# A change to a kernel

A Trainium2 kernel in Tile for eight cores. Each change is traced through the code before it is run; then its result is given, and at the end why.

## The inputs

From the reference program:

~~~python
D_MODEL = 2048
BATCH = 1
SEQ = 512
DEPTH = 1
N_MIXERS = 2
GRID_W = 64
N_HEADS = 16
HEAD_DIM = D_MODEL // N_HEADS
WIN_H_MAX = 8
WIN_W = 16
CONV_WIDTH = 31
D_FF = 4 * D_MODEL
N_CONV_LAYERS = (DEPTH + N_MIXERS - 1) // N_MIXERS
N_NA_LAYERS = DEPTH // N_MIXERS
NORM_EPS = 1e-5
kernel_name = "hybrid_conformer_natten_encoder"
_drawn_inputs = setup_float32
def setup_float32(seed: int = 0) -> dict:
    key = jax.random.key(0)
    ks = jax.random.split(key, 24)
    def nrm(k, shape, scale):
        return jax.random.normal(k, shape, jnp.float32) * scale
    d = D_MODEL
    return {
        "x": nrm(ks[0], (BATCH, SEQ, d), 1.0),
        "norm_mix_g": 1.0 + nrm(ks[1], (DEPTH, d), 0.02),
        "norm_ffn_g": 1.0 + nrm(ks[2], (DEPTH, d), 0.02),
        "final_norm_g": 1.0 + nrm(ks[3], (d,), 0.02),
        "conv_w_pw1": nrm(ks[4], (N_CONV_LAYERS, d, 2 * d), d ** -0.5),
        "conv_b_pw1": nrm(ks[5], (N_CONV_LAYERS, 2 * d), 0.02),
        "conv_w_dw": nrm(ks[6], (N_CONV_LAYERS, CONV_WIDTH, d), CONV_WIDTH ** -0.5),
        "conv_b_dw": nrm(ks[7], (N_CONV_LAYERS, d), 0.02),
        "conv_ln_g": 1.0 + nrm(ks[8], (N_CONV_LAYERS, d), 0.02),
        "conv_ln_b": nrm(ks[9], (N_CONV_LAYERS, d), 0.02),
        "conv_w_pw2": nrm(ks[10], (N_CONV_LAYERS, d, d), d ** -0.5),
        "conv_b_pw2": nrm(ks[11], (N_CONV_LAYERS, d), 0.02),
        "na_w_qkv": nrm(ks[12], (N_NA_LAYERS, d, 3 * d), d ** -0.5),
        "na_b_qkv": nrm(ks[13], (N_NA_LAYERS, 3 * d), 0.02),
        "na_rpb": nrm(ks[14], (N_NA_LAYERS, N_HEADS, 2 * WIN_H_MAX - 1, 2 * WIN_W - 1), 0.1),
        "na_w_o": nrm(ks[15], (N_NA_LAYERS, d, d), d ** -0.5),
        "na_b_o": nrm(ks[16], (N_NA_LAYERS, d), 0.02),
        "ffn_w_up": nrm(ks[17], (DEPTH, d, D_FF), d ** -0.5),
        "ffn_w_down": nrm(ks[18], (DEPTH, D_FF, d), D_FF ** -0.5),
    }
def setup_float32(seed=0):
    import zlib
    import numpy as np
    out = dict(_drawn_inputs(seed))
    spreads = {}
    factors = {'norm_mix_g': 4.394,
     'norm_ffn_g': 3.32,
     'final_norm_g': 8.683,
     'conv_b_pw1': 4.394,
     'conv_ln_g': 4.199,
     'conv_ln_b': 4.88,
     'conv_b_pw2': 3.203,
     'conv_b_dw': 7.13}
    for name, (base, spread) in spreads.items():
        noise = np.random.default_rng([zlib.crc32(name.encode()), seed]).standard_normal(out[name].shape)
        drawn = base * np.exp(spread * noise) if base else spread * noise
        out[name] = __import__('jax').numpy.asarray(drawn.astype(out[name].dtype))
    for name, factor in factors.items():
        out[name] = (out[name] * factor).astype(out[name].dtype)
    return out
def setup_inputs():
    return {k: jnp.asarray(v).astype(jnp.bfloat16) for k, v in setup_float32(0).items()}
~~~

## The kernel

This version passes the check below.

~~~python
from contextlib import ExitStack
import concourse.bass as bass
from concourse import masks, mybir
BF = mybir.dt.bfloat16
F32 = mybir.dt.float32
I32 = mybir.dt.int32
ALU = mybir.AluOpType
ACT = mybir.ActivationFunctionType
ENG = mybir.EngineType
AX = mybir.AxisListType
R8 = ("core_a", "core_b", "hbm")
G8 = [list(range(8))]
T, D, FF = 512, 2048, 8192
EPS = 1e-5
MAGIC = float(0x5F3759DF)
LO, NT = (0, 240), (240, 272)
SBLK = ((0, 112), (0, 128, 144))
def input_shard_spec():
    return {
        "x": (None, None, R8),
        "norm_mix_g": (None, R8),
        "conv_w_dw": (None, None, R8),
        "conv_b_dw": (None, R8),
        "conv_ln_g": (None, R8),
        "conv_ln_b": (None, R8),
        "conv_w_pw2": (None, None, R8),
        "conv_b_pw2": (None, R8),
        "norm_ffn_g": (None, R8),
        "final_norm_g": (R8,),
        "ffn_w_up": (None, None, R8),
        "ffn_w_down": (None, None, R8),
    }
def kernel(tc, ins, outs):
    nc = tc.nc
    V, S, P, TE, SP = nc.vector, nc.scalar, nc.gpsimd, nc.tensor, nc.sync
    out = outs[0][0]
    x = ins["x"][0]
    sync_dep = mybir.DependencyInfo(mybir.DependencyClass.Sync, mybir.DependencyReason.DATA)
    def gate(dma, inst):
        tc.add_manual_dep(dma.ins, inst.ins.name, sync_dep, reason="paces a weights load")
    def rsqrt(pool, v, n, tag, scale=1.0, bias=0.0):
        hx = pool.tile([128, n], F32, name=f"hx_{tag}")
        y = pool.tile([128, n], F32, name=f"y_{tag}")
        t = pool.tile([128, n], F32, name=f"t_{tag}")
        if scale == 1.0 and bias == 0.0:
            z = v
        else:
            zt = pool.tile([128, n], F32, name=f"z_{tag}")
            z = zt[:]
            V.tensor_scalar(out=z, in0=v, scalar1=scale, scalar2=bias, op0=ALU.mult, op1=ALU.add)
        V.tensor_scalar(out=y[:].bitcast(I32), in0=z.bitcast(I32), scalar1=-0.5, scalar2=MAGIC, op0=ALU.mult, op1=ALU.add)
        V.tensor_scalar(out=hx[:], in0=v, scalar1=0.5 * scale, scalar2=0.5 * bias, op0=ALU.mult, op1=ALU.add)
        yb = pool.tile([128, n], BF, name=f"yb_{tag}")
        for o in (y, yb):
            V.tensor_tensor(out=t[:], in0=y[:], in1=y[:], op=ALU.mult)
            V.tensor_tensor(out=t[:], in0=t[:], in1=hx[:], op=ALU.mult)
            V.scalar_tensor_tensor(out=o[:], in0=t[:], scalar=1.5, in1=y[:], op0=ALU.subtract, op1=ALU.mult)
        return yb
    es = ExitStack()
    with es:
        per = es.enter_context(tc.sbuf_pool(name="per", bufs=1))
        wk = es.enter_context(tc.sbuf_pool(name="wk", bufs=2))
        psm = es.enter_context(tc.psum_pool(name="psm", bufs=4))
        pst = es.enter_context(tc.psum_pool(name="pst", bufs=2))
        psc = es.enter_context(tc.psum_pool(name="psc", bufs=2))
        up = [per.tile([128, 16, 256], BF, name=f"up{j}") for j in range(4)]
        dn = [per.tile([128, 8, 2, 256], BF, name=f"dn{j}") for j in range(4)]
        h_all = [[per.tile([128, 8, NT[h]], BF, name=f"ha{h}{c}") for c in range(2)] for h in range(2)]
        ss_all = per.tile([128, 8, 4], F32, name="ssa")
        hnat = per.tile([128, 4, 256], BF, name="hnat")
        r2sq = per.tile([128, 4], F32, name="r2sq")
        gfin = per.tile([128, 256], BF, name="gfin")
        ident = per.tile([128, 128], BF, name="ident")
        s_all = [None, [per.tile([128, 8, NT[1]], BF, name=f"sa1{c}") for c in range(2)]]
        st_all = [per.tile([128, 8, 2, 2 * len(SBLK[h])], F32, name=f"sta{h}") for h in range(2)]
        pw2 = per.tile([128, 16, 256], BF, name="pw2")
        xTr = per.tile([128, 2, 512], BF, name="xTr")
        xTbg = per.tile([128, 2, 512], BF, name="xTbg")
        hb = per.tile([128, 2, 512], BF, name="hb")
        ones1 = per.tile([128, 1], BF, name="ones1")
        prm = per.tile([128, 16], F32, name="prm")
        bg5 = per.tile([128, 2], F32, name="bg5")
        bpg = per.tile([128, 2], F32, name="bpg")
        y = [per.tile([128, 2, NT[h]], BF, name=f"y{h}") for h in range(2)]
        sq = [per.tile([128, 2, NT[h]], BF, name=f"sq{h}") for h in range(2)]
        early = tc.sbuf_pool(name="early", bufs=1)
        ep = early.__enter__()
        s_all[0] = [ep.tile([128, 8, NT[0]], BF, name=f"sa0{c}") for c in range(2)]
        xs = [ep.tile([128, 2, 256], BF, name=f"xs{h}") for h in range(2)]
        xT = [[ep.tile([128, 8, 256], BF, name=f"xT{h}{c}") for c in range(2)] for h in range(2)]
        xg = [[ep.tile([128, 256], BF, name=f"xg{h}{c}") for c in range(2)] for h in range(2)]
        ssx_all = ep.tile([128, 8, 4], F32, name="ssxa")
        rB = ep.tile([128, 512], F32, name="rB")
        w1 = [ep.tile([128, 8, 2, 256], BF, name=f"w1_{c}") for c in range(2)]
        MD = [ep.tile([128, 32, 64], BF, name=f"MD{c}") for c in range(4)]
        U = ep.tile([128, 2, 2, 272], BF, name="U")
        wz = ep.tile([128, 512], BF, name="wz")
        grow = ep.tile([2, 128], BF, name="grow")
        prows = ep.tile([16, 128], BF, name="prows")
        wrow = ep.tile([62, 2, 64], BF, name="wrow")
        gm = ep.tile([128, 2], F32, name="gm")
        man = tc.manual_schedule(engines={ENG.PE, ENG.DVE, ENG.Activation, ENG.SP, ENG.Pool})
        man.__enter__()
        SP.dma_start(out=xs[0][:], in_=x[0:256, :].rearrange("(b p) d -> p b d", p=128))
        pid = SP.partition_id()
        c0 = pid * 256
        S.dma_start(out=grow[:], in_=ins["norm_mix_g"][0].rearrange("(c f) -> c f", f=128))
        S.dma_start(out=xs[1][:], in_=x[256:512, :].rearrange("(b p) d -> p b d", p=128))
        masks.make_identity(nc, ident[:])
        wdv = ins["conv_w_dw"][0].rearrange("t (c j f) -> (t c) j f", c=2, j=2)
        def load_param(e, i):
            nm = ("conv_ln_g", "conv_ln_b", "conv_b_pw2", "norm_ffn_g")[i]
            e.dma_start(out=prows[4 + 2 * i:6 + 2 * i, :], in_=ins[nm][0].rearrange("(c f) -> c f", f=128))
        V.memset(wz[:], 0.0)
        warm = wk.tile([128, 1], F32, name="warm")
        V.memset(warm[:], 0.0)
        S.activation(warm[:], warm[:], ACT.Silu)
        V.memset(U[:], 0.0)
        Tt = ep.tile([128, 2, 2, 32], BF, name="Tt")
        V.memset(Tt[:], 0.0)
        V.memset(ones1[:], 1.0)
        i64 = ep.tile([128, 64], BF, name="i64")
        V.tensor_tensor(out=i64[:], in0=ident[:, 0:64], in1=ident[:, 64:128], op=ALU.add)
        w1v = ins["conv_w_pw1"][0].rearrange("(r c p) (g n) -> p c r g n", c=2, p=128, g=2)
        def load_w1(c, rr, g, after=None):
            d = SP.dma_start(out=w1[c][:, 4 * rr:4 * rr + 4, g, :], in_=w1v[:, c, 4 * rr:4 * rr + 4, g, bass.ds(c0, 256)])
            if after is not None:
                gate(d, after)
        load_w1(0, 0, 1)
        load_w1(0, 0, 0)
        b1 = ins["conv_b_pw1"][0].rearrange("(g n) -> g n", g=2)
        pw2v = ins["conv_w_pw2"][0].rearrange("(k p) n -> p k n", p=128)
        upv = ins["ffn_w_up"][0].rearrange("(k p) n -> p k n", p=128)
        dnv = ins["ffn_w_down"][0].rearrange("(r m p) n -> p r m n", p=128, m=8)
        pieces = []
        for q in range(4):
            ks = slice(4 * q, 4 * q + 4)
            pieces.append((pw2[:, ks, :], pw2v[:, ks, :]))
        for j in range(4):
            for q in range(4):
                ks = slice(4 * q, 4 * q + 4)
                pieces.append((up[j][:, ks, :], upv[:, ks, 256 * j:256 * j + 256]))
        for j in range(4):
            for m in range(2):
                for q in range(2):
                    rs = slice(4 * q, 4 * q + 4)
                    pieces.append((dn[j][:, rs, m, :], dnv[:, rs, 2 * j + m, :]))
        pieces.append((gfin[:], ins["final_norm_g"][:].unsqueeze(0).to_broadcast([128, 256])))
        def feed(after, n=1):
            for _ in range(min(n, len(pieces))):
                o, i = pieces.pop(0)
                gate(SP.dma_start(out=o, in_=i), after)
        pace = {"on": False, "cols": 0}
        def tick(inst, n):
            if pace["on"]:
                pace["cols"] += n
                if pace["cols"] >= 1400:
                    pace["cols"] = 0
                    feed(inst)
        b_a, b_g, ln_g, ln_b, b_p2, g_f = (prm[:, 2 * a:2 * a + 2] for a in range(6))
        b_dw = prm[:, 12:16]
        def warm_pe(n):
            wp = psc.tile([128, 512], F32, name="bc")
            for i in range(n):
                TE.matmul(wp[:], wz[:, 0:128], wz[:], start=(i == 0), stop=(i == n - 1))
        def mix_gain():
            pp = pst.tile([128, 2], BF, name="tr")
            TE.transpose(pp[:], grow[:], ident[0:2, 0:2])
            V.tensor_copy(gm[:], pp[:])
        def params():
            pp = pst.tile([128, 16], BF, name="tr")
            TE.transpose(pp[:], prows[:], ident[0:16, 0:16])
            S.copy(prm[:], pp[:])
            S.activation(bg5[:], pp[:, 2:4], ACT.Copy, scale=0.5)
        def taps():
            pw = psc.tile([64, 2, 62], F32, name="bc")
            for j in range(2):
                TE.matmul(pw[:, j, :], wrow[:, j, :], ident[0:62, 0:62], start=True, stop=True)
            for q in range(2):
                V.tensor_scalar(
                    out=Tt[64 * q:64 * q + 64, :, :, 1 - q:32 - q].rearrange("p c j t -> p j t c"),
                    in0=pw[:].rearrange("p j (t c) -> p j t c", c=2),
                    scalar1=0.5, scalar2=None, op0=ALU.mult)
        def tap_matrix(cj, e, lo=0, hi=32):
            e.tensor_tensor(
                out=MD[cj][:, lo:hi, :], in0=i64[:].unsqueeze(1).to_broadcast([128, hi - lo, 64]),
                in1=Tt[:, cj // 2, cj % 2, lo:hi].unsqueeze(2).to_broadcast([128, hi - lo, 64]), op=ALU.mult)
        def x_half(h, between=None):
            tp = pst.tile([128, 2, 256], BF, name="tr")
            for c in range(2):
                if c == 1 and between is not None:
                    between()
                for b in range(2):
                    TE.transpose(tp[:, c, 128 * b:128 * b + 128], xs[h][:, b, 128 * c:128 * c + 128], ident[:])
            return tp
        def x_half_out(h, tp):
            first = None
            for c in range(2):
                for t in ((0, 128), (128, 256)) if (h, c) == (0, 0) else ((0, 256),):
                    ts = slice(*t)
                    l = V.tensor_scalar(out=xg[h][c][:, ts], in0=tp[:, c, ts], scalar1=gm[:, c:c + 1], scalar2=None, op0=ALU.mult)
                    first = first or l
            S.copy(xTr[:, :, 256 * h:256 * h + 256], tp[:])
            return first
        def send(cc, sem, dst, src):
            inc = cc.remote_dma_broadcast_einops(dst, src, remote_sem=sem, repeat="R p f -> S p R f")
            cc.wait_inc(sem, inc, acquire=[dst])
        def x_stats(h):
            for b in range(2):
                scr = wk.tile([128, 256], BF, name="scr2", bufs=1)
                S.activation(scr[:], xs[h][:, b, :], ACT.Square, accum_out=ssx[:, 2 * h + b:2 * h + b + 1])
        def x_scale():
            v = wk.tile([128, 4], F32, name="xv")
            V.tensor_reduce(out=v[:], in_=ssx_all[:].rearrange("p r s -> p s r"), axis=AX.X, op=ALU.add)
            return rsqrt(wk, v[:], 4, "x", 1.0 / D, EPS)
        def x_scale_rows(r):
            bt = psc.tile([128, 512], F32, name="bc")
            for b in range(4):
                TE.matmul(bt[:, 128 * b:128 * b + 128], r[:, b:b + 1].to_broadcast([128, 128]), ident[:], start=True, stop=True)
            S.copy(rB[:], bt[:])
        def proj_mm(a, h, g, co, c, first, last, rr=None, ts=slice(0, 256)):
            ps = a[2 * co + 1 - g]
            for r in (range(8) if rr is None else range(4 * rr, 4 * rr + 4)):
                l = TE.matmul(ps[:, ts], w1[c][:, r, g, co * 128:co * 128 + 128], xT[h][c][:, r, ts],
                              start=(first and r == 0 and ts.start == 0), stop=(last and r == 7))
                tick(l, 256)
        def glu_gate(a, h, co):
            gp = a[2 * co]
            rb = rB[:, 256 * h:256 * h + 256]
            tg = wk.tile([128, 256], F32, name="tg")
            V.tensor_tensor(out=tg[:], in0=gp[:], in1=rb, op=ALU.mult)
            S.activation(tg[:], tg[:], ACT.Tanh, bias=bg5[:, co:co + 1], scale=0.5)
            return tg
        def glu_a(a, h, co):
            ap = a[2 * co + 1]
            rb = rB[:, 256 * h:256 * h + 256]
            ar = wk.tile([128, 256], F32, name="ar")
            V.tensor_tensor(out=ar[:], in0=ap[:], in1=rb, op=ALU.mult)
            V.tensor_scalar(out=ar[:], in0=ar[:], scalar1=b_a[:, co:co + 1], scalar2=None, op0=ALU.add)
            return ar
        def glu_u(ar, h, co, th, js=(0, 1)):
            i0 = 8 + h * 128
            for j in js:
                for q in range(2):
                    V.scalar_tensor_tensor(
                        out=U[64 * q:64 * q + 64, co, j, i0:i0 + 128], in0=th[64 * j:64 * j + 64, q:256:2], scalar=1.0,
                        in1=ar[64 * j:64 * j + 64, q:256:2], op0=ALU.add, op1=ALU.mult)
        def glu_out(a, h, co, th):
            glu_u(glu_a(a, h, co), h, co, th)
        def conv_mm(h, c):
            n = NT[h] // 2 + 1
            cv = [psm.tile([128, n], F32, name="mm"), psc.tile([128, n], F32, name="bc")]
            for j in range(2):
                cj = 2 * c + j
                for d in range(16):
                    o = LO[h] // 2 + d
                    last = TE.matmul(cv[j][:], MD[cj][:, 2 * d:2 * d + 2, :], U[:, c, j, o:o + n], start=(d == 0), stop=(d == 15))
                    tick(last, n)
            return cv
        def conv_out(h, c, cv):
            n = NT[h] // 2
            for j in range(2):
                js = slice(64 * j, 64 * j + 64)
                for p in range(2):
                    ps = slice(64 * p, 64 * p + 64)
                    o = y[h][js, c, p * n:p * n + n]
                    i = cv[j][ps, p:p + n]
                    b = b_dw[ps, 2 * c + j:2 * c + j + 1]
                    if j == 0:
                        V.tensor_scalar(out=o, in0=i, scalar1=b, scalar2=None, op0=ALU.add)
                    else:
                        S.activation(o, i, ACT.Identity, bias=b)
                V.tensor_tensor(out=sq[h][js, c, :], in0=y[h][js, c, :], in1=y[h][js, c, :], op=ALU.mult)
        def stats(h, cc, sem):
            nb = len(SBLK[h])
            sp_ = pst.tile([128, 2, 2 * nb], F32, name="tr")
            for c in range(2):
                for i, src in enumerate((y[h], sq[h])):
                    for b, t0 in enumerate(SBLK[h]):
                        l = TE.matmul(sp_[:, c, nb * i + b:nb * i + b + 1], src[:, c, t0:t0 + 128], ones1[:], start=True, stop=True)
            ss = wk.tile([128, 2, 2 * nb], F32, name=f"stl{h}")
            V.tensor_scalar(out=ss[:], in0=sp_[:], scalar1=1.0 / D, scalar2=None, op0=ALU.mult)
            inc = cc.remote_dma_broadcast_einops(st_all[h][:], ss[:], remote_sem=sem, repeat="R p c f -> S p R c f")
            cc.wait_inc(sem, inc, acquire=[st_all[h][:]])
            return l
        def ln_stats(h):
            nb = len(SBLK[h])
            e = wk.tile([128, 2 * nb], F32, name=f"lnE{h}")
            first = V.tensor_reduce(out=e[:], in_=st_all[h][:].rearrange("p r c s -> p s (r c)"), axis=AX.X, op=ALU.add)
            v = wk.tile([128, nb], F32, name=f"lnV{h}")
            V.tensor_tensor(out=v[:], in0=e[:, 0:nb], in1=e[:, 0:nb], op=ALU.mult)
            V.tensor_tensor(out=v[:], in0=e[:, nb:2 * nb], in1=v[:], op=ALU.subtract)
            V.tensor_scalar(out=v[:], in0=v[:], scalar1=0.0, scalar2=EPS, op0=ALU.max, op1=ALU.add)
            r = rsqrt(wk, v[:], nb, f"ln{h}")
            mr = wk.tile([128, nb], BF, name=f"lnM{h}")
            V.tensor_tensor(out=mr[:], in0=e[:, 0:nb], in1=r[:], op=ALU.mult)
            return r, mr
        def ln_apply(h, r, mr, cc, sems, between=None):
            bc = []
            for src in (r, mr):
                bt = psc.tile([128, 272], F32, name="bc")
                for b, t0 in enumerate(SBLK[h]):
                    k = max(0, 128 * b - t0)
                    TE.matmul(bt[:, t0 + k:t0 + 128], src[:, b:b + 1].to_broadcast([128, 128]), ident[:, k:128],
                              start=True, stop=True)
                bc.append(bt)
            for c in range(2):
                t1 = wk.tile([128, NT[h]], F32, name="t1")
                V.tensor_tensor(out=t1[:], in0=y[h][:, c, :], in1=bc[0][:, 0:NT[h]], op=ALU.mult)
                V.tensor_tensor(out=t1[:], in0=t1[:], in1=bc[1][:, 0:NT[h]], op=ALU.subtract)
                sl = wk.tile([128, NT[h]], BF, name="sl")
                S.activation(sl[:], t1[:], ACT.Silu, bias=ln_b[:, c:c + 1], scale=ln_g[:, c:c + 1])
                send(cc, sems[c], s_all[h][c][:], sl[:])
                if between is not None:
                    between(c)
        def pw2_mm(h):
            ps = [psm.tile([128, NT[h]], F32, name="mm") for _ in range(2)]
            for c in range(2):
                for m in range(2):
                    for r in range(8):
                        l = TE.matmul(ps[m][:], pw2[:, 2 * r + c, 128 * m:128 * m + 128], s_all[h][c][:, r, :],
                                      start=(c == 0 and r == 0), stop=(c == 1 and r == 7))
                        tick(l, NT[h])
                if c == 0:
                    pace["on"] = False
            return ps
        def pw2_out(h, ps, cc, sems):
            lo, hi = LO[h], LO[h] + NT[h]
            for m in range(2):
                hg = wk.tile([128, NT[h]], BF, name="hg")
                V.scalar_tensor_tensor(out=hg[:].rearrange("d (n p) -> d n p", p=2), in0=ps[m][:].rearrange("d (p n) -> d n p", p=2), scalar=g_f[:, m:m + 1], in1=xTbg[:, m, lo:hi].rearrange("d (n p) -> d n p", p=2),
                                       op0=ALU.mult, op1=ALU.add)
                send(cc, sems[m], h_all[h][m][:], hg[:])
            for m in range(2):
                V.scalar_tensor_tensor(out=hb[:, m, lo:hi].rearrange("d (n p) -> d n p", p=2), in0=ps[m][:].rearrange("d (p n) -> d n p", p=2), scalar=b_p2[:, m:m + 1], in1=xTr[:, m, lo:hi].rearrange("d (n p) -> d n p", p=2),
                                       op0=ALU.add, op1=ALU.add)
        def h_natural(b, ssl):
            tp = pst.tile([128, 256], BF, name="tr")
            for m in range(2):
                TE.transpose(tp[:, 128 * m:128 * m + 128], hb[:, m, 128 * b:128 * b + 128], ident[:])
            V.tensor_copy(hnat[:, b, :], tp[:])
            scr = wk.tile([128, 256], BF, name="scr2", bufs=1)
            S.activation(scr[:], tp[:], ACT.Square, accum_out=ssl[:, b:b + 1])
        def x_residual():
            V.tensor_tensor(out=bpg[:], in0=b_p2, in1=g_f, op=ALU.mult)
            for m in range(2):
                S.activation(xTbg[:, m, :], xTr[:, m, :], ACT.Identity, bias=bpg[:, m:m + 1], scale=g_f[:, m:m + 1])
        def up_mm(h, m, c, ps):
            for r in range(8):
                l = TE.matmul(ps[:], up[m // 2][:, 2 * r + c, 128 * (m % 2):128 * (m % 2) + 128], h_all[h][c][:, r, :],
                              start=(c == 0 and r == 0), stop=(c == 1 and r == 7))
            return l
        def up_out(h, ps):
            rl = wk.tile([128, NT[h]], BF, name="rl")
            S.activation(rl[:], ps[:], ACT.Relu)
            fs = wk.tile([128, NT[h]], BF, name="fs", bufs=4)
            V.tensor_tensor(out=fs[:], in0=rl[:], in1=rl[:], op=ALU.mult)
            return fs
        def up_tile(h):
            return psm.tile([128, NT[h]], F32, name="mm")
        ssx = wk.tile([128, 4], F32, name="ssx")
        with tc.collective(replica_groups=G8, sems=12, stream="a",
                           shared_outs=[t[:] for hh in xT for t in hh] + [t[:] for t in s_all[0] + h_all[0]]
                           + [t[:] for t in st_all] + [ssx_all[:]]) as cc:
            sm = cc.sems
            P.dma_start(out=wrow[:], in_=wdv)
            for i in range(2):
                load_param(P, i)
            warm_pe(4)
            tp0 = x_half(0, mix_gain)
            x_stats(0)
            load_param(S, 3)
            load_param(S, 2)
            S.dma_start(out=prows[12:16, :].rearrange("a (q f) -> a q f", q=2),
                        in_=ins["conv_b_dw"].rearrange("o (c f) -> (o c) f", f=64).unsqueeze(1).to_broadcast([4, 2, 64]))
            l = x_half_out(0, tp0)
            for rr, g in ((1, 1), (1, 0)):
                load_w1(0, rr, g, l)
            for g in range(2):
                SP.dma_start(out=prows[2 * g:2 * g + 2, :], in_=b1[g, bass.ds(c0, 256)].rearrange("(c f) -> c f", f=128))
            for rr in range(2):
                for g in (1, 0):
                    load_w1(1, rr, g)
            send(cc, sm[0], xT[0][0][:, :, 0:128], xg[0][0][:, 0:128])
            send(cc, sm[11], xT[0][0][:, :, 128:256], xg[0][0][:, 128:256])
            x_stats(1)
            send(cc, sm[2], ssx_all[:], ssx[:])
            send(cc, sm[1], xT[0][1][:], xg[0][1][:])
            tp1 = x_half(1)
            warm_pe(7)
            a = [psm.tile([128, 256], F32, name="mm") for _ in range(4)]
            c0_blocks = [(rr, blk) for rr in range(2) for blk in range(2)]
            def c0_block(rr, blk):
                for g in (1, 0):
                    for co in range(2):
                        proj_mm(a, 0, g, co, 0, True, False, rr, slice(128 * blk, 128 * blk + 128))
            c0_block(*c0_blocks[0])
            taps()
            tap_matrix(1, P)
            r = x_scale()
            x_half_out(1, tp1)
            tap_matrix(0, V)
            send(cc, sm[3], xT[1][0][:], xg[1][0][:])
            send(cc, sm[4], xT[1][1][:], xg[1][1][:])
            tap_matrix(2, P)
            tap_matrix(3, V, 0, 16)
            tap_matrix(3, P, 16, 32)
            for rr, blk in c0_blocks[1:]:
                c0_block(rr, blk)
            x_scale_rows(r)
            params()
            for co, rr, g in ((0, 0, 1), (1, 0, 1), (0, 0, 0), (0, 1, 1), (1, 0, 0), (0, 1, 0), (1, 1, 1), (1, 1, 0)):
                proj_mm(a, 0, g, co, 1, False, True, rr)
                pace["on"] = pace["on"] or (co, rr, g) == (0, 1, 0)
            g10 = pst.tile([128, 256], F32, name="tr")
            glu_out(a, 0, 0, glu_gate(a, 0, 0))
            a1 = [g10, None, None, None]
            pace["on"] = True
            proj_mm(a1, 1, 1, 0, 0, True, False)
            cv0 = conv_mm(0, 0)
            pace["on"] = False
            glu_out(a, 0, 1, glu_gate(a, 0, 1))
            conv_out(0, 0, cv0)
            cv1 = conv_mm(0, 1)
            conv_out(0, 1, cv1)
            a = [g10] + [psm.tile([128, 256], F32, name="mm") for _ in range(3)]
            proj_mm(a, 1, 1, 0, 1, False, True)
            stats(0, cc, sm[5])
            pace["on"], pace["cols"] = True, 1400
            x_residual()
            th = glu_gate(a, 1, 0)
            for c in range(2):
                proj_mm(a, 1, 0, 0, c, c == 0, c == 1)
            r, mr = ln_stats(0)
            proj_mm(a, 1, 1, 1, 0, True, False)
            proj_mm(a, 1, 1, 1, 1, False, True, 0)
            ar = glu_a(a, 1, 0)
            ln_apply(0, r, mr, cc, sm[6:8], lambda c: glu_u(ar, 1, 0, th, (c,)))
            proj_mm(a, 1, 1, 1, 1, False, True, 1)
            th = glu_gate(a, 1, 1)
            pace["on"] = False
            for c in range(2):
                proj_mm(a, 1, 0, 1, c, c == 0, c == 1)
            glu_out(a, 1, 1, th)
            cv0 = conv_mm(1, 0)
            conv_out(1, 0, cv0)
            pace["on"], pace["cols"] = True, 1400
            ps = pw2_mm(0)
            pw2_out(0, ps, cc, sm[8:10])
            pace["on"] = True
            cv1 = conv_mm(1, 1)
            conv_out(1, 1, cv1)
            pace["on"] = False
            ups = [up_tile(0), up_tile(0)]
            up_mm(0, 0, 0, ups[0])
            up_mm(0, 1, 0, ups[1])
            feed(stats(1, cc, sm[10]))
        early.__exit__(None, None, None)
        fpool = es.enter_context(tc.sbuf_pool(name="fpool", bufs=1))
        f = [fpool.tile([128, 8, 512], BF, name=f"f{m}") for m in range(8)]
        fin = [up[b][:].rearrange("p k n -> p (k n)")[:, 0:2064].bitcast(F32).rearrange("p (r f) -> p r f", r=8) for b in range(4)]
        with tc.collective(replica_groups=G8, sems=9, stream="b",
                           shared_outs=[t[:] for t in f] + [ss_all[:]]
                           + [t[:] for t in s_all[1] + h_all[1]]) as cc:
            sm = cc.sems
            fwait = [[] for _ in range(4)]
            def send_f(h, m, fs):
                dst = f[m][:, :, LO[h]:LO[h] + NT[h]]
                k = 0 if h == 0 else max(1, m - 4)
                fwait[k].append((cc.remote_dma_broadcast_einops(dst, fs[:], remote_sem=sm[k], repeat="R p f -> S p R f"), dst))
                if m in ((7,) if h == 0 else (5, 6, 7)):
                    cc.wait_inc(sm[k], sum(i for i, _ in fwait[k]), acquire=[d for _, d in fwait[k]])
            for m in range(8):
                if m < 2:
                    u = ups[m]
                else:
                    u = up_tile(0)
                    up_mm(0, m, 0, u)
                if m == 3:
                    ln_apply(1, r, mr, cc, sm[5:7])
                l = up_mm(0, m, 1, u)
                send_f(0, m, up_out(0, u))
                if m not in (0, 2, 3, 5):
                    feed(l, 1 + (m == 7))
                if m == 0:
                    r, mr = ln_stats(1)
                if m == 5:
                    ps = pw2_mm(1)
                    pw2_out(1, ps, cc, sm[7:9])
            ssl = wk.tile([128, 4], F32, name="ssl")
            ups = [up_tile(1), up_tile(1)]
            for m in range(2):
                up_mm(1, m, 0, ups[m])
            for m in range(8):
                if m < 2:
                    u = ups[m]
                else:
                    u = up_tile(1)
                    up_mm(1, m, 0, u)
                l = up_mm(1, m, 1, u)
                send_f(1, m, up_out(1, u))
                feed(l, 1 if m < 6 else len(pieces))
                if m < 4:
                    h_natural(m, ssl)
                if m == 3:
                    send(cc, sm[4], ss_all[:], ssl[:])
            V.tensor_reduce(out=r2sq[:], in_=ss_all[:].rearrange("p r s -> p s r"), axis=AX.X, op=ALU.add)
            V.tensor_scalar(out=r2sq[:], in0=r2sq[:], scalar1=1.0 / D, scalar2=EPS, op0=ALU.mult, op1=ALU.add)
            V.reciprocal(r2sq[:], r2sq[:])
        epst = wk.tile([128, 1], F32, name="epst")
        V.memset(epst[:], EPS)
        root = wk.tile([128, 1], F32, name="root")
        S.activation(root[:], epst[:], ACT.Sqrt)
        fin3 = up[3][:].rearrange("p k n -> p (k n)")[:, 0:2048].bitcast(F32).rearrange("p (r f) -> p r f", r=8)
        sf3 = per.tile([128, 8, 2], F32, name="sf3")
        with tc.collective(replica_groups=G8, sems=6, stream="a", shared_outs=fin[0:3] + [fin3, sf3[:]]) as cc:
            sm = cc.sems
            def inv_rms(ss):
                sf = wk.tile([128, 1], F32, name="sf")
                V.tensor_reduce(out=sf[:], in_=ss, axis=AX.X, op=ALU.add)
                rt = wk.tile([128, 1], F32, name="rt")
                S.activation(rt[:], sf[:], ACT.Sqrt, bias=epst[:, 0:1], scale=1.0 / D)
                rf = wk.tile([128, 1], F32, name="rf")
                V.reciprocal(rf[:], rt[:])
                return rf
            def down(ps, b, lo, hi, ms=range(8)):
                for m in ms:
                    for r in range(8):
                        TE.matmul(ps[:], f[m][:, r, 128 * b:128 * b + 128], dn[m // 2][:, r, m % 2, lo:hi],
                                  start=(m == 0 and r == 0), stop=(m == 7 and r == 7))
            d01 = [psm.tile([128, 256], F32, name="mm") for _ in range(2)]
            down(d01[0], 0, 0, 256, range(6))
            down(d01[1], 1, 0, 256, range(2))
            for b in range(3):
                if b < 2:
                    ps = d01[b]
                    down(ps, b, 0, 256, range(2 if b else 6, 8))
                else:
                    ps = psm.tile([128, 256], F32, name="mm")
                    down(ps, b, 0, 256)
                h2 = wk.tile([128, 256], F32, name="h2")
                V.scalar_tensor_tensor(out=h2[:], in0=ps[:], scalar=r2sq[:, b:b + 1], in1=hnat[:, b, :],
                                       op0=ALU.mult, op1=ALU.add)
                msg = wk.tile([128, 129], F32, name="msg")
                scr = wk.tile([128, 256], BF, name="scr2", bufs=1)
                S.activation(scr[:], h2[:], ACT.Square, accum_out=msg[:, 128:129])
                V.tensor_tensor(out=msg[:, 0:128].bitcast(BF), in0=h2[:], in1=gfin[:], op=ALU.mult)
                send(cc, sm[b], fin[b], msg[:])
                rf = inv_rms(fin[b][:, :, 128:129].rearrange("p r s -> p s r"))
                ot = wk.tile([128, 8, 256], BF, name="scr")
                ov = out[128 * b:128 * b + 128, :].rearrange("p (r f) -> p r f", r=8)
                for i in range(2):
                    rs = slice(4 * i, 4 * i + 4)
                    V.tensor_scalar(out=ot[:, rs], in0=fin[b][:, rs, 0:128].bitcast(BF), scalar1=rf[:, 0:1], scalar2=None, op0=ALU.mult)
                    SP.dma_start(out=ov[:, rs], in_=ot[:, rs])
            b = 3
            sq3 = wk.tile([128, 2], F32, name="sq3")
            for hf, (lo, hi) in enumerate(((0, 192), (192, 256))):
                n = hi - lo
                ps = psm.tile([128, n], F32, name="mm")
                down(ps, b, lo, hi)
                h2 = wk.tile([128, n], F32, name="h2")
                V.scalar_tensor_tensor(out=h2[:], in0=ps[:], scalar=r2sq[:, b:b + 1], in1=hnat[:, b, lo:hi],
                                       op0=ALU.mult, op1=ALU.add)
                scr = wk.tile([128, 256], BF, name="scr2", bufs=1)
                S.activation(scr[:, 0:n], h2[:], ACT.Square, accum_out=sq3[:, hf:hf + 1])
                msg = wk.tile([128, n // 2], F32, name="msg3")
                V.tensor_tensor(out=msg[:].bitcast(BF), in0=h2[:], in1=gfin[:, lo:hi], op=ALU.mult)
                if hf == 1:
                    send(cc, sm[5], sf3[:], sq3[:])
                send(cc, sm[3 + hf], fin3[:, :, lo // 2:hi // 2], msg[:])
            rf = inv_rms(sf3[:].rearrange("p r s -> p (r s)"))
            ot = wk.tile([128, 8, 256], BF, name="scr")
            ov = out[128 * b:128 * b + 128, :].rearrange("p (r f) -> p r f", r=8)
            for i in range(4):
                rs = slice(2 * i, 2 * i + 2)
                if i < 3:
                    V.tensor_scalar(out=ot[:, rs], in0=fin3[:, rs].bitcast(BF), scalar1=rf[:, 0:1], scalar2=None, op0=ALU.mult)
                    SP.dma_start(out=ov[:, rs], in_=ot[:, rs])
                else:
                    S.activation(ot[:, rs], fin3[:, rs].bitcast(BF), ACT.Copy, scale=rf[:, 0:1])
                    S.dma_start(out=ov[:, rs], in_=ot[:, rs])
        man.__exit__(None, None, None)
~~~

## The check

Each version is built for the chip and then run in the instruction-level simulator with its race detector on. The run must end, and the outputs must be finite and agree with the reference within bounds. A version can fail by a data race, a semaphore race, a deadlock, NaN or inf, wrong values, a read of memory that it has not written, or a refusal by the build. The simulator fills memory that was never written with NaN and refuses most reads of bytes that still belong to an earlier tile. Tile gives a tile its slot at its first write; tiles of one tag take their slots in the order in which the code first writes them, while other ready work may be reordered; a deadlock over slots is found when the kernel is built.

## Change 1, to the kernel above

~~~diff
--- before.py
+++ after.py
@@ -78,7 +78,7 @@
         xTbg = per.tile([128, 2, 512], BF, name="xTbg")
         hb = per.tile([128, 2, 512], BF, name="hb")
         ones1 = per.tile([128, 1], BF, name="ones1")
-        prm = per.tile([128, 16], F32, name="prm")
+        prm = per.tile([128, 24], F32, name="prm")
         bg5 = per.tile([128, 2], F32, name="bg5")
         bpg = per.tile([128, 2], F32, name="bpg")
         y = [per.tile([128, 2, NT[h]], BF, name=f"y{h}") for h in range(2)]
@@ -93,10 +93,17 @@
         rB = ep.tile([128, 512], F32, name="rB")
         w1 = [ep.tile([128, 8, 2, 256], BF, name=f"w1_{c}") for c in range(2)]
         MD = [ep.tile([128, 32, 64], BF, name=f"MD{c}") for c in range(4)]
-        U = ep.tile([128, 2, 2, 272], BF, name="U")
+        U = ep.tile([128, 2, 2, 136], BF, name="U")
+        Un = [ep.tile([128, 4, 72], BF, name=f"Un{c}") for c in range(2)]
+        U4 = [ep.tile([128, 4, 76], BF, name=f"U4{c}") for c in range(2)]
+        T4 = ep.tile([128, 2, 4, 36], BF, name="T4")
+        M4 = []
+        for i in range(8):
+            v = dn[1 + i // 3][:].rearrange("p r m n -> p (r m n)")
+            M4.append(v[:, 1152 * (i % 3):1152 * (i % 3) + 1152].rearrange("p (s f) -> p s f", f=32))
         wz = ep.tile([128, 512], BF, name="wz")
         grow = ep.tile([2, 128], BF, name="grow")
-        prows = ep.tile([16, 128], BF, name="prows")
+        prows = ep.tile([24, 128], BF, name="prows")
         wrow = ep.tile([62, 2, 64], BF, name="wrow")
         gm = ep.tile([128, 2], F32, name="gm")
         man = tc.manual_schedule(engines={ENG.PE, ENG.DVE, ENG.Activation, ENG.SP, ENG.Pool})
@@ -118,9 +125,14 @@
         V.memset(U[:], 0.0)
         Tt = ep.tile([128, 2, 2, 32], BF, name="Tt")
         V.memset(Tt[:], 0.0)
+        P.memset(T4[:], 0.0)
+        for c in range(2):
+            P.memset(U4[c][:], 0.0)
         V.memset(ones1[:], 1.0)
         i64 = ep.tile([128, 64], BF, name="i64")
         V.tensor_tensor(out=i64[:], in0=ident[:, 0:64], in1=ident[:, 64:128], op=ALU.add)
+        i32 = ep.tile([128, 32], BF, name="i32")
+        V.tensor_tensor(out=i32[:], in0=i64[:, 0:32], in1=i64[:, 32:64], op=ALU.add)
         w1v = ins["conv_w_pw1"][0].rearrange("(r c p) (g n) -> p c r g n", c=2, p=128, g=2)
         def load_w1(c, rr, g, after=None):
             d = SP.dma_start(out=w1[c][:, 4 * rr:4 * rr + 4, g, :], in_=w1v[:, c, 4 * rr:4 * rr + 4, g, bass.ds(c0, 256)])
@@ -158,7 +170,7 @@
                     pace["cols"] = 0
                     feed(inst)
         b_a, b_g, ln_g, ln_b, b_p2, g_f = (prm[:, 2 * a:2 * a + 2] for a in range(6))
-        b_dw = prm[:, 12:16]
+        b_dw, b_dw4 = prm[:, 12:16], prm[:, 16:24]
         def warm_pe(n):
             wp = psc.tile([128, 512], F32, name="bc")
             for i in range(n):
@@ -168,8 +180,8 @@
             TE.transpose(pp[:], grow[:], ident[0:2, 0:2])
             V.tensor_copy(gm[:], pp[:])
         def params():
-            pp = pst.tile([128, 16], BF, name="tr")
-            TE.transpose(pp[:], prows[:], ident[0:16, 0:16])
+            pp = pst.tile([128, 24], BF, name="tr")
+            TE.transpose(pp[:], prows[:], ident[0:24, 0:24])
             S.copy(prm[:], pp[:])
             S.activation(bg5[:], pp[:, 2:4], ACT.Copy, scale=0.5)
         def taps():
@@ -181,6 +193,16 @@
                     out=Tt[64 * q:64 * q + 64, :, :, 1 - q:32 - q].rearrange("p c j t -> p j t c"),
                     in0=pw[:].rearrange("p j (t c) -> p j t c", c=2),
                     scalar1=0.5, scalar2=None, op0=ALU.mult)
+            pw = psc.tile([32, 4, 62], F32, name="bc")
+            for g in range(4):
+                TE.matmul(pw[:, g, :], wrow[:, g // 2, 32 * (g % 2):32 * (g % 2) + 32], ident[0:62, 0:62], start=True, stop=True)
+            for q in range(4):
+                S.activation(T4[32 * q:32 * q + 32, :, :, 4 - q:35 - q].rearrange("p c g t -> p g t c"),
+                             pw[:].rearrange("p g (t c) -> p g t c", c=2), ACT.Copy, scale=0.5)
+        def tap_matrix4(i, e):
+            e.tensor_tensor(
+                out=M4[i], in0=i32[:].unsqueeze(1).to_broadcast([128, 36, 32]),
+                in1=T4[:, i // 4, i % 4, :].unsqueeze(2).to_broadcast([128, 36, 32]), op=ALU.mult)
         def tap_matrix(cj, e, lo=0, hi=32):
             e.tensor_tensor(
                 out=MD[cj][:, lo:hi, :], in0=i64[:].unsqueeze(1).to_broadcast([128, hi - lo, 64]),
@@ -238,15 +260,49 @@
             V.tensor_tensor(out=ar[:], in0=ap[:], in1=rb, op=ALU.mult)
             V.tensor_scalar(out=ar[:], in0=ar[:], scalar1=b_a[:, co:co + 1], scalar2=None, op0=ALU.add)
             return ar
-        def glu_u(ar, h, co, th, js=(0, 1)):
-            i0 = 8 + h * 128
-            for j in js:
+        def glu_n(ar, co, th, lo, hi, k):
+            o = Un[co][:, :, k:k + (hi - lo) // 4].rearrange("p q i -> p i q")
+            V.scalar_tensor_tensor(out=o, in0=th[:, lo:hi].rearrange("p (i q) -> p i q", q=4), scalar=1.0,
+                                   in1=ar[:, lo:hi].rearrange("p (i q) -> p i q", q=4), op0=ALU.add, op1=ALU.mult)
+        def spread4(co, g):
+            for q in range(4):
+                V.tensor_copy(U4[co][32 * q:32 * q + 32, g, 0:72], Un[co][32 * g:32 * g + 32, q, :])
+        def glu_u(ar, co, th):
+            i0 = 8
+            for j in range(2):
                 for q in range(2):
                     V.scalar_tensor_tensor(
                         out=U[64 * q:64 * q + 64, co, j, i0:i0 + 128], in0=th[64 * j:64 * j + 64, q:256:2], scalar=1.0,
                         in1=ar[64 * j:64 * j + 64, q:256:2], op0=ALU.add, op1=ALU.mult)
-        def glu_out(a, h, co, th):
-            glu_u(glu_a(a, h, co), h, co, th)
+        def glu_out(a, co, th):
+            ar = glu_a(a, 0, co)
+            glu_u(ar, co, th)
+            glu_n(ar, co, th, 224, 256, 0)
+        def conv4_mm(c):
+            n = NT[1] // 4
+            cv = [psm.tile([128, 2, n], F32, name="mm"), psc.tile([128, 2, n], F32, name="bc")]
+            for g in range(4):
+                for d in range(9):
+                    l = TE.matmul(cv[g % 2][:, g // 2, :], M4[4 * c + g][:, 4 * d:4 * d + 4, :], U4[c][:, g, d:d + n],
+                                  start=(d == 0), stop=(d == 8))
+                    tick(l, n)
+            return cv
+        def conv4_out(c, cv):
+            n = NT[1] // 4
+            for g in range(4):
+                gs = slice(32 * g, 32 * g + 32)
+                for p in range(4):
+                    ps = slice(96 - 32 * p, 128 - 32 * p)
+                    o = y[1][gs, c, p * n:p * n + n]
+                    i = cv[g % 2][ps, g // 2, :]
+                    b = b_dw4[ps, 4 * c + g:4 * c + g + 1]
+                    if g % 2 == 0:
+                        V.tensor_scalar(out=o, in0=i, scalar1=b, scalar2=None, op0=ALU.add)
+                    else:
+                        S.activation(o, i, ACT.Identity, bias=b)
+                if g % 2:
+                    gs = slice(32 * g - 32, 32 * g + 32)
+                    V.tensor_tensor(out=sq[1][gs, c, :], in0=y[1][gs, c, :], in1=y[1][gs, c, :], op=ALU.mult)
         def conv_mm(h, c):
             n = NT[h] // 2 + 1
             cv = [psm.tile([128, n], F32, name="mm"), psc.tile([128, n], F32, name="bc")]
@@ -328,11 +384,11 @@
             lo, hi = LO[h], LO[h] + NT[h]
             for m in range(2):
                 hg = wk.tile([128, NT[h]], BF, name="hg")
-                V.scalar_tensor_tensor(out=hg[:].rearrange("d (n p) -> d n p", p=2), in0=ps[m][:].rearrange("d (p n) -> d n p", p=2), scalar=g_f[:, m:m + 1], in1=xTbg[:, m, lo:hi].rearrange("d (n p) -> d n p", p=2),
+                V.scalar_tensor_tensor(out=hg[:].rearrange("d (n p) -> d n p", p=2 + 2 * h), in0=ps[m][:].rearrange("d (p n) -> d n p", p=2 + 2 * h), scalar=g_f[:, m:m + 1], in1=xTbg[:, m, lo:hi].rearrange("d (n p) -> d n p", p=2 + 2 * h),
                                        op0=ALU.mult, op1=ALU.add)
                 send(cc, sems[m], h_all[h][m][:], hg[:])
             for m in range(2):
-                V.scalar_tensor_tensor(out=hb[:, m, lo:hi].rearrange("d (n p) -> d n p", p=2), in0=ps[m][:].rearrange("d (p n) -> d n p", p=2), scalar=b_p2[:, m:m + 1], in1=xTr[:, m, lo:hi].rearrange("d (n p) -> d n p", p=2),
+                V.scalar_tensor_tensor(out=hb[:, m, lo:hi].rearrange("d (n p) -> d n p", p=2 + 2 * h), in0=ps[m][:].rearrange("d (p n) -> d n p", p=2 + 2 * h), scalar=b_p2[:, m:m + 1], in1=xTr[:, m, lo:hi].rearrange("d (n p) -> d n p", p=2 + 2 * h),
                                        op0=ALU.add, op1=ALU.add)
         def h_natural(b, ssl):
             tp = pst.tile([128, 256], BF, name="tr")
@@ -373,6 +429,8 @@
             load_param(S, 2)
             S.dma_start(out=prows[12:16, :].rearrange("a (q f) -> a q f", q=2),
                         in_=ins["conv_b_dw"].rearrange("o (c f) -> (o c) f", f=64).unsqueeze(1).to_broadcast([4, 2, 64]))
+            S.dma_start(out=prows[16:24, :].rearrange("a (q f) -> a q f", q=4),
+                        in_=ins["conv_b_dw"].rearrange("o (c f) -> (o c) f", f=32).unsqueeze(1).to_broadcast([8, 4, 32]))
             l = x_half_out(0, tp0)
             for rr, g in ((1, 1), (1, 0)):
                 load_w1(0, rr, g, l)
@@ -405,6 +463,8 @@
             tap_matrix(2, P)
             tap_matrix(3, V, 0, 16)
             tap_matrix(3, P, 16, 32)
+            tap_matrix4(0, P)
+            tap_matrix4(1, P)
             for rr, blk in c0_blocks[1:]:
                 c0_block(rr, blk)
             x_scale_rows(r)
@@ -413,19 +473,22 @@
                 proj_mm(a, 0, g, co, 1, False, True, rr)
                 pace["on"] = pace["on"] or (co, rr, g) == (0, 1, 0)
             g10 = pst.tile([128, 256], F32, name="tr")
-            glu_out(a, 0, 0, glu_gate(a, 0, 0))
+            glu_out(a, 0, glu_gate(a, 0, 0))
             a1 = [g10, None, None, None]
             pace["on"] = True
             proj_mm(a1, 1, 1, 0, 0, True, False)
             cv0 = conv_mm(0, 0)
             pace["on"] = False
-            glu_out(a, 0, 1, glu_gate(a, 0, 1))
+            glu_out(a, 1, glu_gate(a, 0, 1))
             conv_out(0, 0, cv0)
             cv1 = conv_mm(0, 1)
             conv_out(0, 1, cv1)
             a = [g10] + [psm.tile([128, 256], F32, name="mm") for _ in range(3)]
             proj_mm(a, 1, 1, 0, 1, False, True)
             stats(0, cc, sm[5])
+            tap_matrix4(2, P)
+            tap_matrix4(4, P)
+            tap_matrix4(3, V)
             pace["on"], pace["cols"] = True, 1400
             x_residual()
             th = glu_gate(a, 1, 0)
@@ -435,21 +498,32 @@
             proj_mm(a, 1, 1, 1, 0, True, False)
             proj_mm(a, 1, 1, 1, 1, False, True, 0)
             ar = glu_a(a, 1, 0)
-            ln_apply(0, r, mr, cc, sm[6:8], lambda c: glu_u(ar, 1, 0, th, (c,)))
+            def spread(c):
+                if c == 0:
+                    glu_n(ar, 0, th, 0, 256, 8)
+                for g in ((0,), (1, 2, 3))[c]:
+                    spread4(0, g)
+            ln_apply(0, r, mr, cc, sm[6:8], spread)
+            tap_matrix4(5, P)
+            tap_matrix4(6, P)
             proj_mm(a, 1, 1, 1, 1, False, True, 1)
             th = glu_gate(a, 1, 1)
             pace["on"] = False
             for c in range(2):
                 proj_mm(a, 1, 0, 1, c, c == 0, c == 1)
-            glu_out(a, 1, 1, th)
-            cv0 = conv_mm(1, 0)
-            conv_out(1, 0, cv0)
+            ar = glu_a(a, 1, 1)
+            glu_n(ar, 1, th, 0, 256, 8)
+            cv0 = conv4_mm(0)
+            conv4_out(0, cv0)
+            for g in range(4):
+                spread4(1, g)
+            tap_matrix4(7, V)
             pace["on"], pace["cols"] = True, 1400
             ps = pw2_mm(0)
             pw2_out(0, ps, cc, sm[8:10])
             pace["on"] = True
-            cv1 = conv_mm(1, 1)
-            conv_out(1, 1, cv1)
+            cv1 = conv4_mm(1)
+            conv4_out(1, cv1)
             pace["on"] = False
             ups = [up_tile(0), up_tile(0)]
             up_mm(0, 0, 0, ups[0])
~~~

### Trace

1. The diff, hunk by hunk.
   - `prm` grows to 24 columns and `prows` to 24 rows.
   - `U` shrinks to 136. `Un`, `U4`, `T4` and `i32` are new in `ep`. `M4` is eight views into `dn[1..3]`.
   - Pool memsets `T4` and `U4`; VectorE builds `i32`.
   - `b_dw4` is new, and `params` transposes 24 rows.
   - `taps` takes a second `bc` tile, and ScalarE fills `T4`. `tap_matrix4` is new.
   - `glu_u` loses `h`. `glu_n`, `spread4`, `conv4_mm` and `conv4_out` are new (tags `mm`, `bc`).
   - `pw2_out` unpermutes by `2 + 2 * h`.
   - One more ScalarE DMA fills `prows[16:24]`.
   - The main flow places the eight `tap_matrix4` calls, the spreads and the two `conv4` calls.

2. Space, since the sum is large.
   - `per`: `up`, `dn` and `h_all` 81920, `s_all[1]` 8704, `pw2` 8192, `xTr`, `xTbg` and `hb` 6144, `y` and `sq` 4096, others including `prm` at 96 come to 3872. Total 112928.
   - `ep`: 63104 through `MD`, then `U` 1088, `Un` 1152, `U4` 1216, `T4` 576, the rest 2272. Total 69408.
   - `wk`: about 26368, with `scr` 8192 the largest.
   - The sum is 208704. The Trainium skill gives about 208 KiB usable per partition, which is 212992. It fits with about 4,100 bytes spare; growth is 1952. `fpool` needs 65536 where `early` had 69408.

3. Does a weight load land in `dn[1..3]` while `M4` is in use? A view covers 1152 elements, three per tile end at 3456 of 4096. Feeds are counted against `cols >= 1400`; pieces 0..19 are `pw2` and `up`, 20..23 are `dn[0]`, and `dn[1]` begins at piece 24.
   - The last two `proj_mm` of the list: 8 × 256, one feed, 512 left.
   - `proj_mm(a1, ...)`: feed 2, 1024 left. `conv_mm(0, 0)`, n = 121: feeds 3, 4, 5.
   - After `stats(0)`, cols = 1400: sixteen matmuls give feeds 6, 7, 8 with 768 left; the next sixteen give 9, 10, 11.
   - `pw2_mm(0)`, c = 0, n = 240: feeds 12, 13, 14, with 720 left.
   - `conv4_mm(1)`, n = 68, 36 matmuls: feed 15 at matmul 10, feed 16 at 31. `feed(stats(1, ...))` is 17.
   So in code order every `dn[1..3]` load follows the last `M4` read, and Tile makes the DMA wait for those reads. `down` reads the weights after that. No overwrite.

4. Are the taps in the right slots? `T4[32 * q..., 4 - q:35 - q]` puts tap t in slot 4 − q + t. Matmul d uses slots 4d + s, so t = 4d + s − 4 + q, and the result is at partition 32s + f.
   `U4` index i holds token 224 + 4i + q: `glu_n(ar, co, th, 224, 256, 0)` writes k = 0..7, and `glu_n(..., 0, 256, 8)` writes 8..71 for tokens 256..511. Output n, phase p is token 240 + 4n + p. Input minus output is 4d + q − p − 16, so the tap wanted is 4d + q − p − 1. Equality gives s = 3 − p, which is `slice(96 - 32 * p, 128 - 32 * p)`.
   Edges: d = 8, s = 3, q = 0 is slot 35, outside 4..34 and zero. d + n reaches 8 + 67 = 75, inside 76; columns 72..75 are the Pool zeros, tokens 512..527. The numbers agree.

5. Channels. `wrow[:, g // 2, 32 * (g % 2):...]` selects channels 32g..32g+31 of a 128 chunk, and its rows (t c) match `"p g (t c) -> p g t c"`. `tap_matrix4(i)` uses `T4[:, i // 4, i % 4]`, and `conv4_mm` reads `M4[4 * c + g]`. `i64` is one where p mod 64 = f; adding its halves gives p mod 32 = f, as the 32-column blocks need. `prows[16:24]` row 4c + g repeats 32 biases four times, so `b_dw4[ps, 4c + g]` holds the right bias on every `ps`. The 0.5 in the ScalarE copy keeps the old tap scale.

6. Is every byte written before its read? `Un[0]` is filled by `glu_out(a, 0, ...)` and by `spread(0)` before `spread4(0, 0)`. Groups 1..3 follow in `spread(1)`, before `conv4_mm(0)`. `ar` and `th` are not rebound until `ln_apply` returns, so the closure sees half 1, co 0. `Un[1]` is complete before `spread4(1, g)`.
   M4 0..3 are built before `conv4_mm(0)`; 4..6 on Pool and 7 on VectorE before `conv4_mm(1)`. `T4` is zeroed by Pool before ScalarE fills it, and Tile orders the overlap. No unwritten read.

7. Does the smaller `U` still serve half 0? `conv_mm(0, c)` reads d to d + 121, at most 136, and `glu_u` writes 8..135 over the memset. No call of `conv_mm(1, ...)` remains. Closed.

8. PSUM. In `conv4_mm`, g = 0 and g = 2 share a bank at columns 0..67 and 68..135. The Trainium skill says the first matmul of a group clears bits over the bank, not data; group 0 is finished before group 2 starts, so its sums stay. The four tap matmuls each stand alone.
   In `conv4_out`, VectorE reads only `cv[0]` and ScalarE only `cv[1]`, so their banks differ. The second `pw` has its own `bc` slot. 992 and 544 bytes fit a bank.

9. Slots and waits. Per conv, one `mm` and one `bc` are taken as before. The added `bc` in `taps` reuses a warm-up slot whose matmuls lie earlier on the PE queue; its reader on ScalarE waits on the `T4` memset at the head of Pool's work and on the PE. Pool's added products need `i32` and `T4`, neither of which waits on a later Pool instruction. No cycle is visible.

10. Operands. Stationary `M4[...][:, 4d:4d+4, :]` is 128 columns, moving is 68. The 32-partition slices start at 0, 32, 64 or 96. Pool touches only SBUF. `T4` is written through three free dimensions. The two SBUF inputs of `sq` begin on the same partition.

11. Token order of half 1. `y[1]` column p·68 + n carries through `stats`, `ln_apply`, `s_all[1]` and `pw2_mm(1)` alike on every core. `pw2_out` with p = 4 reads `(p n)` and writes `(n p)`, restoring natural order for `hg` and `hb`. Half 0 keeps 2.

12. No fault was found. The riskiest access is `M4` inside `dn[1..3]`; it closes because `feed` has popped only 17 pieces by the end of `stats(1)`, and the `dn[1]` pieces begin at index 24. The remaining doubt is a builder limit on space or operand form. The forecast is that the version passes.

Verdict before the run: it passes the check (chance of passing: 85 in 100).

### Result

The version read memory that it had not written, or went out of bounds.

~~~text
concourse.bass_interp.WorkerFailure: Worker process crashed during simulation: 1 (exit code 1), 2 (exit code 1), 6 (exit code 1), 8 (exit code 1)
Worker 1 raised RuntimeError: Attempt to read data for sbuf tensor up3_112 (id: 9) accessed memory that's uninitialized
(The other workers' errors are in this exception's `raised`, and on stderr.)
~~~

## Trying a fix

Worker 1 reports an uninitialized read of `up3_112`, tile `up[3]`; the other workers' errors are not printed. Step 3's 17 feeds through `feed(stats(1, ...))` are right, so pieces 0..16 are issued. Stream b feeds after m = 1 and m = 4, adding pieces 17 and 18. `up_mm(0, 6, 0, u)` then reads all k of `up[3]`, but piece 19, k 12..15, is only fed after m = 6. Before the change, `conv_mm(1, 1)` ticked 32 × 137 and, from 720, fed three times; `conv4_mm(1)` ticks 36 × 68 = 2448 and feeds twice. A repair must supply one feed before m = 6. The feed at `stats(1, ...)` restores 18 at that point, so every later count is the old one.

~~~diff
--- before.py
+++ after.py
@@ -529,5 +529,5 @@
             up_mm(0, 0, 0, ups[0])
             up_mm(0, 1, 0, ups[1])
-            feed(stats(1, cc, sm[10]))
+            feed(stats(1, cc, sm[10]), 2)
         early.__exit__(None, None, None)
         fpool = es.enter_context(tc.sbuf_pool(name="fpool", bufs=1))
~~~

Pieces 0..17 are issued by the end of `stats(1, ...)`; m = 1 and m = 4 bring 18 and 19, so `up[3]` is whole in code order before m = 6 and Tile makes the matmuls wait. `dn[1]` still begins at piece 24, after the last `M4` read. No space, slot or semaphore count changes. The remaining risk is a fault in the new convolution's values or ordering that the early stop hid; steps 4 to 11 speak against one. Chance of passing: 90 in 100.

The patched version passed the check.

The run confirms that one more feed at `stats(1, ...)` completes `up[3]` before its first read, and shows no second fault in the new convolution; the patched version was not run on a chip. One sentence before the run says too much: `up_mm(0, 6, 0, u)` has c = 0 and reads only the even k of `up[3]`, through `2 * r + c`. Of piece 19 it reads k 12 and 14, and the following `up_mm(0, 6, 1, u)` reads k 13 and 15; both come before the feed of m = 6. The patch cures the fault. It gives up separate pacing there, since two loads wait for one matmul. Another place to mend is `tick(l, n)` in `conv4_mm`.

## Why change 1 failed

The rule comes from the check: memory must be written before it is read. Tile orders accesses as the code traces them, so it cannot make a read wait for a load that the code issues later. Before the change only the feed count protected these lines, and it had nothing to spare: piece 19 went out at m = 4. A chip would be harmed (not run): the matmul would use whatever bytes lie there as weights.

The trace in hindsight. Step 3 counted correctly, "feed 15 at matmul 10, feed 16 at 31" and 17 after `stats(1)`, but tested that number only from above: no `dn[1]` load too early. It did not ask whether fewer feeds could do harm.

Step 6, "Is every byte written before its read?", visited only the tiles of the new convolution path (`Un`, `U4`, `M4`, `T4`, and `ar` and `th`), and not the paced weights, whose loads `feed` issues. Its conclusion "No unwritten read" was therefore false. Step 12 then used 17 as the closing reason.

The printed line `if m not in (0, 2, 3, 5):` allows just two feeds before m = 6, so 18 are needed by `stats(1)`. Counting the removed `conv_mm(1, 1)` in the way of step 3 would have shown the lost feed before any run. The patched version supplies it and leaves the upper bound of step 3 intact, since 18 is still below 24.

The remaining counts of step 3 hold on recount.

To carry over. When loads are paced by counted matmul columns and a change alters, adds or removes counted matmuls, recount the feeds and check that each load is issued before the first read of the bytes it brings, as well as not too early for the bytes it overwrites.
